# A change to a kernel

A Trainium2 kernel in Tile. Each change is traced through the code before it is run; then its result is given, and at the end why.

## The inputs

From the reference program:

~~~python
D_MODEL = 2048
BATCH = 1
SEQ = 256
DEPTH = 1
D_MIX = D_MODEL
C_CONV = D_MIX // 2
HEAD_DIM = 64
N_HEADS = (D_MIX - C_CONV) // HEAD_DIM
N_KV = 2
GROUP = N_HEADS // N_KV
ATTN_W = N_HEADS * HEAD_DIM
KV_W = N_KV * HEAD_DIM
CONV_WIDTH = 31
WINDOW = 128
BLOCK = 128
LN_EPS = 1e-5
NEG_INF = -1e30
DEEPNORM_ALPHA = (2 * DEPTH) ** 0.25
DEEPNORM_BETA = (8 * DEPTH) ** -0.25
SPLIT_SIZES = (C_CONV, C_CONV, C_CONV, ATTN_W, KV_W, KV_W, ATTN_W)
D_IN = sum(SPLIT_SIZES)
SPLIT_POINTS = tuple(int(p) for p in np.cumsum(SPLIT_SIZES)[:-1])
DEPTH_2 = 2
N_A_LAYERS = DEPTH_2 // 2
N_B_LAYERS = DEPTH_2 - N_A_LAYERS
HEAD_DIM_2 = 128
N_HEADS_2 = D_MODEL // HEAD_DIM_2
N_KV_A = 4
GROUP_A = N_HEADS_2 // N_KV_A
IDX_HEADS = 16
IDX_DIM = 64
INDEX_TOPK = 256
PLE_DIM = 256
ROPE_THETA = 10000.0
A_BLOCK = 64
B_BLOCK = 128
DN_ALPHA = (2 * DEPTH_2) ** 0.25
DN_BETA = (8 * DEPTH_2) ** -0.25
ATTN_W_2 = N_HEADS_2 * HEAD_DIM_2
KV_W_A = N_KV_A * HEAD_DIM_2
NEG_BIG = -1e30
def setup_inputs(seed=0):
    out = dict(first_inputs(seed))
    for name, value in second_inputs(seed + 1).items():
        if name != "x":
            out[name + "_2"] = value
    return out
def setup_inputs(seed=0):
    import zlib
    import numpy as np
    out = dict(_drawn_inputs(seed))
    spreads = {}
    factors = {'b_in': 8.0,
     'conv_b': 8.0,
     'conv_ln_g': 4.219,
     'conv_ln_b': 24.898,
     'sinks': 58.457,
     'b_out': 3.775,
     'ln_b': 3.309}
    for name, (base, spread) in spreads.items():
        noise = np.random.default_rng([zlib.crc32(name.encode()), seed]).standard_normal(out[name].shape)
        drawn = base * np.exp(spread * noise) if base else spread * noise
        out[name] = __import__('jax').numpy.asarray(drawn.astype(out[name].dtype))
    for name, factor in factors.items():
        out[name] = (out[name] * factor).astype(out[name].dtype)
    return out
~~~

## The kernel

This version passes the check below.

~~~python
import math
from collections import deque
from contextlib import ExitStack
import numpy as np
import concourse.bass as bass
import concourse.tile as tile
from concourse import mybir
from concourse._compat import with_exitstack
from concourse.masks import make_identity
F32 = mybir.dt.float32
F32R = mybir.dt.float32r
I32 = mybir.dt.int32
AF = mybir.ActivationFunctionType
ALU = mybir.AluOpType
AX = mybir.AxisListType
P = 128
S = 256
D = 2048
KT = D // P
NB = D // 512
EPS = 1e-5
ALPHA1 = 2.0 ** 0.25
ALPHA2 = math.sqrt(2.0)
TAPS = 31
CONV_RATE = 4
BIG = 1e30
THETA = 10000.0
KPG = 2
LOW = tuple(range(8))
HIGH = tuple(range(8, 16))
ALL = tuple(range(16))
def _c(start, n):
    return ((start, n),)
CV, CG, CT, QQ, KK, VV, AG = 0, 1024, 2048, 3072, 4096, 4224, 4352
def _pairs(base, j):
    return tuple(r for i in range(4 * j, 4 * j + 4) for r in ((base + 64 * i, 64), (base + 512 + 64 * i, 64)))
CHUNKS_1 = {
    **{f"vg{c}": ((CV + 256 * c, 256), (CG + 256 * c, 256)) for c in range(4)},
    "kv": _c(KK, 256),
    "q0": _pairs(QQ, 0),
    "ag0": _pairs(AG, 0),
    "q1": _pairs(QQ, 1),
    "ag1": _pairs(AG, 1),
    "cg0": _c(CT, 512),
    "cg1": _c(CT + 512, 512),
}
CHUNKS_1 = {key: (ranges, ALL) for key, ranges in CHUNKS_1.items()}
CHUNKS_O1 = {f"{h}{c}": (_c(512 * c, 512), k) for h, k in (("a", HIGH), ("c", LOW)) for c in range(4)}
QI, WI, KI = 5120, 6144, 6160
CHUNKS_2 = {
    "i0": (_c(QI, 384), ALL),
    "i1": (_c(QI + 384, 384), ALL),
    "i2": ((*_c(QI + 768, 256), (WI, 16), (KI, 64)), ALL),
    "k": (_c(2048, 512), ALL),
    "v": (_c(2560, 512), ALL),
    **{f"{n}{c}": (_c(o + 512 * c, 512), ALL) for c in range(4) for n, o in (("q", 0), ("g", 3072))},
}
CHUNKS_SQ = {f"{c}": (_c(512 * c, 512), ALL) for c in range(4)}
CHUNKS_PLE = {f"{c}": (_c(512 * c, 512), (0, 1)) for c in range(4)}
CHUNKS_KV = {f"{n}{c}": (_c(o + 512 * c, 512), ALL) for c in range(4) for n, o in (("k", 0), ("v", 2048))}
CHUNKS_QB = {f"{n}{c}": (_c(o + 512 * c, 512), ALL) for c in range(4) for n, o in (("q", 0), ("g", 2048))}
STREAMS = {
    "w_in": CHUNKS_1,
    "w_out": CHUNKS_O1,
    "w_in_a_2": CHUNKS_2,
    "w_out_a_2": CHUNKS_SQ,
    "w_ple0": CHUNKS_PLE,
    "w_gate0": CHUNKS_SQ,
    "w_kv_b_2": CHUNKS_KV,
    "w_q_b_2": CHUNKS_QB,
    "w_out_b_2": CHUNKS_SQ,
    "w_ple1": CHUNKS_PLE,
    "w_gate1": CHUNKS_SQ,
}
def _cols(ranges):
    return sum(n for _, n in ranges)
def _column_tiles(chunks):
    out, at = {}, 0
    for key, (ranges, _) in chunks.items():
        out[key] = at
        at += _cols(ranges) // P
    return out
def _offsets(chunks):
    out, at = {}, 0
    for key, (ranges, kts) in chunks.items():
        out[key] = at
        at += _cols(ranges) * P * len(kts)
    return out, at
class Side:
    def __init__(self):
        self.lanes = {}
    def add(self, gen, rate=1, lane="main"):
        self.lanes.setdefault(lane, deque()).append([gen, rate])
    def _step(self, q):
        gen, rate = q[0]
        for _ in range(rate):
            try:
                next(gen)
            except StopIteration:
                q.popleft()
                return
    def pump(self):
        for q in self.lanes.values():
            if q:
                self._step(q)
    def drain(self, lane=None):
        for name, q in self.lanes.items():
            while q and lane in (None, name):
                self._step(q)
@with_exitstack
def tile_net(ctx: ExitStack, tc: tile.TileContext, t: dict, out: bass.AP):
    nc = tc.nc
    ctx.enter_context(nc.allow_low_precision("operands split into exact parts"))
    const = ctx.enter_context(tc.tile_pool(name="const", bufs=1))
    units = ctx.enter_context(tc.tile_pool(name="units", bufs=30))
    half = ctx.enter_context(tc.tile_pool(name="half", bufs=11))
    wraw = ctx.enter_context(tc.tile_pool(name="wraw", bufs=4))
    whi = ctx.enter_context(tc.tile_pool(name="whi", bufs=4))
    wlo = ctx.enter_context(tc.tile_pool(name="wlo", bufs=4))
    small = ctx.enter_context(tc.tile_pool(name="small", bufs=4))
    acc = ctx.enter_context(tc.tile_pool(name="acc", bufs=4, space=bass.MemoryType.PSUM))
    aux = ctx.enter_context(tc.tile_pool(name="aux", bufs=4, space=bass.MemoryType.PSUM))
    side = Side()
    offsets = {name: _offsets(chunks)[0] for name, chunks in STREAMS.items()}
    count = [0]
    def uid(s):
        count[0] += 1
        return f"{s}_{count[0]}"
    def unit(shape=(P, 2, 512), dt=F32):
        return units.tile(list(shape), dt, tag="u", name=uid("u"))
    def short(shape=(P, 384), dt=F32):
        return half.tile(list(shape), dt, tag="h", name=uid("h"))
    def bank(name, n=512):
        return aux.tile([P, n], F32, tag="aux", name=uid(name))
    ident = const.tile([P, P], F32, name="ident")
    make_identity(nc, ident)
    identr = const.tile([P, P], F32R, name="identr")
    nc.vector.tensor_copy(identr, ident)
    eps = const.tile([P, 1], F32, name="eps")
    nc.vector.memset(eps, EPS)
    ones_mean = const.tile([P, P], F32, name="ones_mean")
    nc.vector.memset(ones_mean, 1.0 / 1024.0)
    mask1 = const.tile([P, 384], F32, name="mask1")
    nc.gpsimd.memset(mask1, 0.0)
    def keep(ap, base, cm, step, op, fill):
        nc.gpsimd.affine_select(
            out=ap, in_=ap, pattern=[[step, ap.shape[-1]]], compare_op=op, fill=fill, base=base,
            channel_multiplier=cm,
        )
    keep(mask1[:, 0:128], 0, 1, -1, ALU.is_ge, -BIG)
    keep(mask1[:, 128:256], 0, -1, 1, ALU.is_gt, -BIG)
    keep(mask1[:, 256:384], 0, 1, -1, ALU.is_ge, -BIG)
    mask2 = const.tile([P, 384], F32, name="mask2")
    nc.gpsimd.memset(mask2, -BIG)
    keep(mask2[:, 0:128], 0, 1, -1, ALU.is_ge, -2 * BIG)
    keep(mask2[:, 256:384], 0, 1, -1, ALU.is_ge, -2 * BIG)
    m3f = short((P, P))
    nc.gpsimd.memset(m3f, 0.0)
    keep(m3f, 0, -1, 1, ALU.is_gt, -BIG)
    mask3 = const.tile([P, P], F32R, name="mask3")
    nc.vector.tensor_copy(mask3, m3f)
    trif = short((P, P))
    nc.gpsimd.memset(trif, -1.0)
    negones = const.tile([P, P], F32R, name="negones")
    nc.vector.tensor_copy(negones, trif)
    keep(trif, 0, 1, -1, ALU.is_ge, 0.0)
    negtri = const.tile([P, P], F32R, name="negtri")
    nc.vector.tensor_copy(negtri, trif)
    def split_w(raw, n):
        hi = whi.tile([P, KPG * n], F32R, tag="hi", name=uid("whi"))
        lo = wlo.tile([P, KPG * n], F32R, tag="lo", name=uid("wlo"))
        nc.scalar.copy(hi, raw)
        nc.vector.tensor_tensor(lo, raw, hi.bitcast(F32), ALU.subtract)
        return hi, lo
    def granules(stream, key, events):
        ranges, kts = STREAMS[stream][key]
        n = _cols(ranges)
        src = t[stream]
        at = offsets[stream][key]
        for g in range(0, len(kts), KPG):
            if events and g in events:
                events[g]()
            raw = wraw.tile([P, KPG * n], F32, tag="raw", name=uid("raw"))
            nc.sync.dma_start(
                raw,
                bass.AP(tensor=src.tensor, offset=src.offset + at, ap=[[KPG * n, P], [1, KPG * n]]),
            )
            at += P * KPG * n
            hi, lo = split_w(raw, n)
            for j in range(KPG):
                ws = slice(j * n, (j + 1) * n)
                yield kts[g + j], g + j == 0, g + j == len(kts) - 1, hi[:, ws], lo[:, ws]
            side.pump()
    def gemm(stream, key, act, events=None):
        n = _cols(STREAMS[stream][key][0])
        ps = [acc.tile([P, 512], F32, tag="acc", name=uid("acc")) for _ in range(2)]
        for kt, first, last, wh, wl in granules(stream, key, events):
            for tt in range(2):
                ah, al = act(kt, slice(tt * P, (tt + 1) * P))
                o = ps[tt][:, :n]
                nc.tensor.matmul(o, ah, wh, start=first, stop=False)
                nc.tensor.matmul(o, ah, wl, start=False, stop=False)
                nc.tensor.matmul(o, al, wh, start=False, stop=last)
        return [p[:, :n] for p in ps]
    def gemm_T(stream, key, act):
        nf = _cols(STREAMS[stream][key][0]) // P
        ps = [acc.tile([P, 2, S], F32, tag="acc", name=uid("acc")) for _ in range(nf // 2)]
        for kt, first, last, wh, wl in granules(stream, key, None):
            ah, al = act(kt, slice(0, S))
            for f in range(nf):
                o = ps[f // 2][:, f % 2, :]
                fs = slice(f * P, (f + 1) * P)
                nc.tensor.matmul(o, wh[:, fs], ah, start=first and f % 2 == 0, stop=False)
                nc.tensor.matmul(o, wh[:, fs], al, start=False, stop=False)
                nc.tensor.matmul(o, wl[:, fs], ah, start=False, stop=last and f % 2 == 1)
        return ps
    class Act:
        def __init__(self, kts=ALL):
            quarters = sorted({kt // 4 for kt in kts})
            self.hi = {q: unit((P, 4, S), F32R) for q in quarters}
            self.lo = {q: unit((P, 4, S), F32R) for q in quarters}
        def __call__(self, kt, s):
            q, k = divmod(kt, 4)
            return self.hi[q][:, k, s], self.lo[q][:, k, s]
        def put(self, kt, n, src):
            q, k = divmod(kt, 4)
            hi, lo = self.hi[q][:, k:k + n, :], self.lo[q][:, k:k + n, :]
            nc.scalar.copy(hi, src)
            nc.vector.tensor_tensor(lo, src, hi.bitcast(F32), ALU.subtract)
    def transposes(blocks):
        pt = bank("pt")
        for i, b in enumerate(blocks):
            nc.tensor.transpose(pt[:, i * P:(i + 1) * P], b, ident)
        return pt
    def transpose_into(act, kt, nat, f0, n=2):
        blocks = [nat[:, tt, f0 + k * P:f0 + (k + 1) * P] for k in range(n) for tt in range(2)]
        pt = transposes(blocks)
        act.put(kt, n, pt[:, :n * S].rearrange("p (k s) -> p k s", k=n))
    def turn_T(dst, nat, blocks):
        for k in range(0, blocks, 2):
            m = min(2, blocks - k)
            pt = transposes([nat[:, tt, (k + i) * P:(k + i + 1) * P] for i in range(m) for tt in range(2)])
            nc.scalar.copy(dst[:, k:k + m, :], pt[:, :m * S].rearrange("p (k s) -> p k s", k=m))
    def row(src, at, n):
        r = short((P, n))
        nc.sync.dma_start(
            r, bass.AP(tensor=src.tensor, offset=src.offset + at, ap=[[0, P], [1, n]])
        )
        return r
    def rsqrt(out_, var, new):
        l, r, h = new(), new(), new()
        nc.scalar.activation(l, var, AF.Ln, bias=eps)
        nc.scalar.activation(r, l, AF.Exp, scale=-0.5)
        nc.vector.tensor_scalar(h, var, EPS, -0.5, ALU.add, ALU.mult)
        nc.vector.tensor_tensor(l, r, r, ALU.mult)
        nc.vector.tensor_tensor(l, l, h, ALU.mult)
        nc.vector.scalar_tensor_tensor(out_, l, 1.5, r, ALU.add, ALU.mult)
    class Norm:
        def __init__(self, z, g, b, at):
            self.z, self.g, self.b, self.at = z, g, b, at
            self.stats = [small.tile([P, NB, 6], F32, tag=f"st{tt}", name=uid("st"), bufs=1) for tt in range(2)]
        def stat(self, tt, c):
            nc.vector.bn_stats(self.stats[tt][:, c, :], self.z[c][:, tt, :])
        def rows(self):
            self.gr = [row(self.g, self.at + c * 512, 512) for c in range(2)]
            self.br = [row(self.b, self.at + c * 512, 512) for c in range(2)]
        def apply(self, act):
            mv, rs = [], []
            for tt in range(2):
                m = small.tile([P, 2], F32, tag=f"mv{tt}", name=uid("mv"), bufs=1)
                nc.vector.bn_aggr(m, self.stats[tt])
                r = small.tile([P, 1], F32, tag=f"rs{tt}", name=uid("rs"), bufs=1)
                rsqrt(r, m[:, 1:2], lambda: small.tile([P, 1], F32, tag="nt", name=uid("nt"), bufs=6))
                mv.append(m)
                rs.append(r)
            for c in range(NB):
                if c < 2:
                    g, b = self.gr[c], self.br[c]
                else:
                    g = row(self.g, self.at + c * 512, 512)
                    b = row(self.b, self.at + c * 512, 512)
                for tt in range(2):
                    zz = self.z[c][:, tt, :]
                    nc.vector.scalar_tensor_tensor(zz, zz, mv[tt][:, 0:1], g, ALU.subtract, ALU.mult)
                    nc.vector.scalar_tensor_tensor(zz, zz, rs[tt], b, ALU.mult, ALU.add)
                for k in range(0, 4, 2):
                    transpose_into(act, c * 4 + k, self.z[c], k * P)
    xact = Act()
    for q in range(4):
        raw = unit((P, 4, S))
        for k in range(0, 4, 2):
            nc.sync.dma_start(raw[:, k:k + 2, :], t["xT"][:, 4 * q + k:4 * q + k + 2, :])
            xact.put(4 * q + k, 2, raw[:, k:k + 2, :])
    convw = const.tile([P, 8, TAPS], F32, name="convw")
    nc.gpsimd.dma_start(convw, t["conv_w"])
    convp = const.tile([P, 3, 8], F32, name="convp")
    nc.gpsimd.dma_start(convp, t["conv_p"])
    sink = const.tile([P, 16], F32, name="sink")
    nc.gpsimd.dma_start(sink, bass.AP(tensor=t["sinks"].tensor, offset=t["sinks"].offset, ap=[[0, P], [1, 16]]))
    nsink = const.tile([P, 16], F32, name="nsink")
    nc.vector.tensor_scalar(nsink, sink, -1.0, None, ALU.mult)
    tiles1 = _column_tiles(CHUNKS_1)
    bias1 = const.tile([P, 42], F32, name="bias1")
    nc.gpsimd.dma_start(bias1, t["b_in"])
    def projected(key, out_, func, skip=0):
        ps = gemm_T("w_in", key, xact)
        for f in range(skip, 2 * len(ps)):
            b = tiles1[key] + f
            nc.scalar.activation(out_[:, f - skip, :], ps[f // 2][:, f % 2, :], func, bias=bias1[:, b:b + 1])
        return ps
    hT = [unit((P, 4, S)) for _ in range(2)]
    cacc = [unit((P, 4, S)) for _ in range(2)]
    def conv(ct):
        h, o = hT[ct // 4][:, ct % 4, :], cacc[ct // 4][:, ct % 4, :]
        for d in range(TAPS):
            w = convw[:, ct, TAPS - 1 - d:TAPS - d]
            if d == 0:
                nc.vector.tensor_scalar(o, h, w, convp[:, 0, ct:ct + 1], ALU.mult, ALU.add)
            else:
                nc.vector.scalar_tensor_tensor(o[:, d:], h[:, :S - d], w, o[:, d:], ALU.mult, ALU.add)
            yield
    def glu(c):
        sg = short((P, 2, S))
        ps = projected(f"vg{c}", sg, AF.Sigmoid, 2)
        for f in range(2):
            ct, b = 2 * c + f, tiles1[f"vg{c}"] + f
            nc.vector.scalar_tensor_tensor(
                hT[ct // 4][:, ct % 4, :], ps[0][:, f, :], bias1[:, b:b + 1], sg[:, f, :], ALU.add, ALU.mult
            )
            side.add(conv(ct), CONV_RATE, "conv")
    QUERIES = (slice(0, 128), slice(128, 384))
    def soften(heads, mask, scale):
        n = len(heads)
        sc = unit((P, n, 384))
        negm = small.tile([P, n, 2], F32, tag="negm", name=uid("negm"))
        den = small.tile([P, n, 2], F32, tag="den", name=uid("den"))
        for i, (q, k, h) in enumerate(heads):
            ps = bank("s", 384)
            nc.tensor.matmul(ps[:, 0:128], q[:, 0:128], k[:, 0:128], start=True, stop=True)
            nc.tensor.matmul(ps[:, 128:384], q[:, 128:256], k, start=True, stop=True)
            for tt, cs in enumerate(QUERIES):
                nc.vector.tensor_tensor_reduce(
                    sc[:, i, cs], ps[:, cs], mask[:, cs], -scale, 3e38 if h is None else nsink[:, h:h + 1],
                    ALU.add, ALU.min, negm[:, i, tt:tt + 1],
                )
        yield
        es = small.tile([P, n, 2], F32, tag="es", name=uid("es"))
        for i, (q, k, h) in enumerate(heads):
            for tt, cs in enumerate(QUERIES):
                nc.scalar.activation(
                    sc[:, i, cs], sc[:, i, cs], AF.Exp, bias=negm[:, i, tt:tt + 1], scale=-1.0,
                    accum_out=den[:, i, tt:tt + 1],
                )
            if h is not None:
                nc.scalar.activation(es[:, i, :], negm[:, i, :], AF.Exp, bias=sink[:, h:h + 1])
        if heads[0][2] is not None:
            nc.vector.tensor_tensor(den, den, es, ALU.add)
        nc.vector.reciprocal(den, den)
        for i in range(n):
            for tt, cs in enumerate(QUERIES):
                nc.vector.tensor_scalar(sc[:, i, cs], sc[:, i, cs], den[:, i, tt:tt + 1], None, ALU.mult)
        yield
        out_ = []
        for i in range(n):
            pt = bank("pT", 384)
            for b in range(3):
                nc.tensor.transpose(pt[:, b * P:(b + 1) * P], sc[:, i, b * P:(b + 1) * P], ident)
            pb = short()
            nc.scalar.copy(pb, pt)
            out_.append(pb)
        yield out_
    def weigh(o, v, p, first=True, last=True):
        nc.tensor.matmul(o, v[0], p[:, 0:256], start=first, stop=False)
        nc.tensor.matmul(o[:, 128:256], v[1], p[:, 256:384], start=False, stop=last)
    def gate_into(act, kt, n, o, gate):
        y = short((P, n, S))
        nc.vector.tensor_tensor(y, o, gate, ALU.mult)
        act.put(kt, n, y)
    yact = Act(HIGH)
    qT = [unit((P, 4, S)) for _ in range(2)]
    kvT = short((P, 2, S))
    v1 = short((P, 2, P))
    sagT = {}
    def attn1(i):
        rows = (slice(0, 64), slice(64, 128))
        gen = soften([(qT[i // 4][r, i % 4, :], kvT[r, 0, :], 8 * j + i) for j, r in enumerate(rows)], mask1, 0.125)
        for probs in gen:
            yield
        while i // 4 not in sagT:
            yield
        po = bank("o1", S)
        for r, p in zip(rows, probs):
            weigh(po[r, :], [v1[:, tt, r] for tt in range(2)], p)
        gate_into(yact, 8 + i, 1, po.rearrange("p (k s) -> p k s", k=1), sagT[i // 4][:, i % 4:i % 4 + 1, :])
        yield
    cgT = [unit((P, 4, S)) for _ in range(2)]
    def conv_norm():
        pm = bank("cm", S)
        for ct in range(8):
            nc.tensor.matmul(pm, ones_mean, cacc[ct // 4][:, ct % 4, :], start=ct == 0, stop=ct == 7)
        mean = short((P, S))
        nc.scalar.copy(mean, pm)
        yield
        pv = bank("cv", S)
        for ct in range(8):
            o = cacc[ct // 4][:, ct % 4, :]
            nc.vector.tensor_tensor(o, o, mean, ALU.subtract)
            sq = short((P, S))
            nc.scalar.activation(sq, o, AF.Square)
            nc.tensor.matmul(pv, ones_mean, sq, start=ct == 0, stop=ct == 7)
            if ct % 4 == 3:
                yield
        var = short((P, S))
        nc.scalar.copy(var, pv)
        rs = short((P, S))
        rsqrt(rs, var, lambda: short((P, S)))
        yield
        for ct in range(8):
            o = cacc[ct // 4][:, ct % 4, :]
            nc.vector.tensor_tensor(o, o, rs, ALU.mult)
            nc.scalar.activation(o, o, AF.Silu, bias=convp[:, 2, ct:ct + 1], scale=convp[:, 1, ct:ct + 1])
            nc.vector.tensor_tensor(o, o, cgT[ct // 4][:, ct % 4, :], ALU.mult)
            cact.put(ct, 1, cacc[ct // 4][:, ct % 4:ct % 4 + 1, :])
            if ct % 2:
                yield
    def residual(c):
        for tt in range(2):
            nc.sync.dma_start(z[c][:, tt, :], t["x"][tt * P:(tt + 1) * P, c * 512:(c + 1) * 512])
        br = row(t["b_out"], c * 512, 512)
        for tt in range(2):
            zz = z[c][:, tt, :]
            nc.vector.scalar_tensor_tensor(zz, zz, ALPHA1, br, ALU.mult, ALU.add)
    z = {}
    glu(0)
    glu(1)
    glu(2)
    glu(3)
    projected("kv", kvT, AF.Identity)
    pt = transposes([kvT[:, 1, tt * P:(tt + 1) * P] for tt in range(2)])
    nc.scalar.copy(v1, pt[:, :S].rearrange("p (k s) -> p k s", k=2))
    for j in range(2):
        projected(f"q{j}", qT[j], AF.Identity)
        for i in range(4 * j, 4 * j + 4):
            side.add(attn1(i), 1, "ab"[i % 2])
        sag = unit((P, 4, S))
        projected(f"ag{j}", sag, AF.Silu)
        sagT[j] = sag
    for j in range(2):
        projected(f"cg{j}", cgT[j], AF.Silu)
    cact = Act(LOW)
    side.add(conv_norm(), 1, "conv")
    def y1(kt, s):
        return cact(kt, s) if kt < 8 else yact(kt, s)
    side.drain("a")
    side.drain("b")
    for c in range(NB):
        z[c] = unit()
        residual(c)
        ps = gemm("w_out", f"a{c}", y1)
        for tt in range(2):
            nc.vector.tensor_tensor(z[c][:, tt, :], z[c][:, tt, :], ps[tt], ALU.add)
    side.drain()
    ln = Norm(z, t["ln_g"], t["ln_b"], 0)
    for c in range(NB):
        ps = gemm("w_out", f"c{c}", y1)
        for tt in range(2):
            nc.vector.tensor_tensor(z[c][:, tt, :], z[c][:, tt, :], ps[tt], ALU.add)
            ln.stat(tt, c)
    class Ple:
        def __init__(self, i):
            self.i = i
            raw = short((P, 2, S))
            nc.sync.dma_start(raw, t["pT"][i])
            self.hi = short((P, 2, S), F32R)
            self.lo = short((P, 2, S), F32R)
            nc.scalar.copy(self.hi, raw)
            nc.vector.tensor_tensor(self.lo, raw, self.hi.bitcast(F32), ALU.subtract)
            self.o = {}
        def act(self, kt, s):
            return self.hi[:, kt, s], self.lo[:, kt, s]
        def chunk(self, c):
            ps = gemm(f"w_ple{self.i}", str(c), self.act)
            self.o[c] = unit()
            for tt in range(2):
                nc.scalar.copy(self.o[c][:, tt, :], ps[tt])
    def block_end(i, yact, w_out, pre, final):
        ln = Norm(z, t["ln_g_2"], t["ln_b_2"], i * D)
        for c in range(NB):
            ps = gemm(w_out, str(c), yact, {12: side.drain} if c == 0 else None)
            if c == NB - 1:
                ln.rows()
            for tt in range(2):
                nc.vector.scalar_tensor_tensor(z[c][:, tt, :], z[c][:, tt, :], ALPHA2, ps[tt], ALU.mult, ALU.add)
                ln.stat(tt, c)
        for c in pre:
            ple[i].chunk(c)
        nact = Act()
        ln.apply(nact)
        xn = None if final else Act()
        for c in range(NB):
            cs = slice(c * 512, (c + 1) * 512)
            ps = gemm(f"w_gate{i}", str(c), nact)
            for tt in range(2):
                sg = short((P, 512))
                zz = z[c][:, tt, :]
                nc.scalar.activation(sg, ps[tt], AF.Sigmoid)
                nc.vector.tensor_tensor(sg, sg, ple[i].o[c][:, tt, :], ALU.mult)
                nc.vector.tensor_tensor(zz, zz, sg, ALU.add)
                if final:
                    nc.sync.dma_start(out[tt * P:(tt + 1) * P, cs], zz)
            if not final:
                for k in range(0, 4, 2):
                    transpose_into(xn, c * 4 + k, z[c], k * P)
        return xn
    ple = {}
    ple[0] = Ple(0)
    ln.rows()
    ple[0].chunk(0)
    ple[0].chunk(1)
    posi = const.tile([P, 2], I32, name="posi")
    nc.gpsimd.dma_start(posi, t["pos"])
    posf = const.tile([P, 2], F32, name="posf")
    nc.vector.tensor_copy(posf, posi)
    inv = short((P, 64))
    nc.gpsimd.dma_start(inv, t["inv"])
    ang = short((P, 2, 64))
    turn = short((P, 2, 64))
    for tt in range(2):
        nc.vector.tensor_scalar(ang[:, tt, :], inv, posf[:, tt:tt + 1], None, ALU.mult)
    MAGIC = 12582912.0
    nc.vector.tensor_scalar(turn, ang, 1.0 / (2 * math.pi), MAGIC, ALU.mult, ALU.add)
    nc.vector.tensor_scalar(turn, turn, MAGIC, None, ALU.subtract)
    C1 = 6.28125
    C2 = round((2 * math.pi - C1) * 2 ** 20) / 2 ** 20
    C3 = 2 * math.pi - C1 - C2
    for cc in (C1, C2, C3):
        nc.vector.scalar_tensor_tensor(ang, turn, -cc, ang, ALU.mult, ALU.add)
    LIM = 3.1415925
    nc.vector.tensor_scalar(ang, ang, -LIM, LIM, ALU.max, ALU.min)
    cos = const.tile([P, 2, 64], F32, name="cos")
    sin = const.tile([P, 2, 2, 64], F32, name="sin")
    halfpi = const.tile([P, 1], F32, name="halfpi")
    nc.vector.memset(halfpi, math.pi / 2)
    nc.scalar.activation(sin[:, :, 1, :], ang, AF.Sin)
    nc.scalar.activation(turn, ang, AF.Abs)
    nc.scalar.activation(cos, turn, AF.Sin, bias=halfpi, scale=-1.0)
    nc.vector.tensor_scalar(sin[:, :, 0, :], sin[:, :, 1, :], -1.0, None, ALU.mult)
    cosi = const.tile([P, 2, 32], F32, name="cosi")
    sini = const.tile([P, 2, 2, 32], F32, name="sini")
    nc.vector.tensor_copy(cosi, cos[:, :, 0:64:2])
    nc.vector.tensor_copy(sini, sin[:, :, :, 0:64:2])
    def rope(dst, src, tt, heads, hd):
        cs, sn = (cos, sin) if hd == 64 else (cosi, sini)
        x = src.rearrange("p (h r d) -> p h r d", r=2, d=hd)
        o = dst.rearrange("p (h r d) -> p h r d", r=2, d=hd)
        w = short((P, heads, 2, hd))
        nc.vector.tensor_tensor(
            o, x, cs[:, tt, :].unsqueeze(1).unsqueeze(1).broadcast_to([P, heads, 2, hd]), ALU.mult
        )
        for r in range(2):
            nc.vector.tensor_tensor(
                w[:, :, r, :], x[:, :, 1 - r, :],
                sn[:, tt, r, :].unsqueeze(1).broadcast_to([P, heads, hd]), ALU.mult,
            )
        nc.vector.tensor_tensor(o, o, w, ALU.add)
    xact = Act()
    ln.apply(xact)
    qiT = [unit((P, 3, S)), unit((P, 3, S)), unit((P, 2, S))]
    kiT = const.tile([P, S], F32, name="kiT")
    wi = const.tile([P, 2, 16], F32, name="wi")
    idx, work, bias2 = short(), short(), short()
    for c, heads in ((0, 6), (1, 6), (2, 4)):
        ps = gemm("w_in_a_2", f"i{c}", xact)
        nat = unit((P, 2, heads * 64))
        for tt in range(2):
            rope(nat[:, tt, :], ps[tt][:, :heads * 64], tt, heads, 32)
        turn_T(qiT[c], nat, heads // 2)
        if c == 2:
            kd = short((P, 2, 128))
            for tt in range(2):
                nc.vector.tensor_scalar(wi[:, tt, :], ps[tt][:, 256:272], 1.0 / 32.0, None, ALU.mult)
                rope(kd[:, tt, 0:64], ps[tt][:, 272:336], tt, 1, 32)
                nc.vector.tensor_copy(kd[:, tt, 64:128], kd[:, tt, 0:64])
            pt = transposes([kd[:, tt, :] for tt in range(2)])
            nc.scalar.copy(kiT, pt[:, :S])
    def index():
        for h in range(16):
            rows = slice(64 * (h % 2), 64 * (h % 2) + 64)
            ps = bank("ix", 384)
            qh = qiT[h // 2 // 3][:, h // 2 % 3, :]
            nc.tensor.matmul(ps[:, 0:128], qh[rows, 0:128], kiT[rows, 0:128], start=True, stop=True)
            nc.tensor.matmul(ps[:, 128:384], qh[rows, 128:256], kiT[rows, :], start=True, stop=True)
            r = short()
            nc.scalar.activation(r, ps, AF.Relu)
            for tt, cs in ((0, slice(0, 128)), (1, slice(128, 384))):
                w = wi[:, tt, h:h + 1]
                if h == 0:
                    nc.vector.tensor_scalar(idx[:, cs], r[:, cs], w, None, ALU.mult)
                else:
                    nc.vector.scalar_tensor_tensor(idx[:, cs], r[:, cs], w, idx[:, cs], ALU.mult, ALU.add)
            if h % 2:
                yield
        keep(idx[:, 0:128], 0, 1, -1, ALU.is_ge, -BIG)
        keep(idx[:, 256:384], 0, 1, -1, ALU.is_ge, -BIG)
        nc.vector.tensor_copy(work, idx)
        for r in range(8):
            for cs in (slice(0, 128), slice(128, 384)):
                m8 = small.tile([P, 8], F32, tag="m8", name=uid("m8"))
                nc.vector.max(m8, work[:, cs])
                nc.vector.match_replace(out=work[:, cs], in_to_replace=m8, in_values=work[:, cs], imm_value=-3e38)
            if r % 2:
                yield
        nc.vector.tensor_tensor(work, work, idx, ALU.not_equal)
        nc.vector.scalar_tensor_tensor(bias2, work, BIG, mask2, ALU.mult, ALU.add)
        yield
    side.add(index())
    kT2 = unit((P, 4, S))
    ps = gemm("w_in_a_2", "k", xact)
    nat = unit()
    for tt in range(2):
        rope(nat[:, tt, :], ps[tt], tt, 4, 64)
    turn_T(kT2, nat, 4)
    v2 = unit()
    ps = gemm("w_in_a_2", "v", xact)
    for tt in range(2):
        nc.scalar.copy(v2[:, tt, :], ps[tt])
    yact = Act()
    SCALE2 = 128.0 ** -0.5
    def attn2(qT2, c, heads, sgT):
        gen = soften([(qT2[:, h, :], kT2[:, c, :], None) for h in heads], bias2, SCALE2)
        for probs in gen:
            yield
        while c not in sgT:
            yield
        po = bank("o2").rearrange("p (k s) -> p k s", k=2)
        for i, p in enumerate(probs):
            weigh(po[:, i, :], [v2[:, tt, c * P:(c + 1) * P] for tt in range(2)], p, i == 0, i == 1)
        gate_into(yact, 4 * c + heads[0], 2, po, sgT[c][:, heads[0]:heads[0] + 2, :])
        yield
    def silu_chunk(stream, key, act):
        ps = gemm_T(stream, key, act)
        sg = unit((P, 4, S))
        for f in range(2):
            nc.scalar.activation(sg[:, 2 * f:2 * f + 2, :], ps[f], AF.Silu)
        return sg
    sgT = {}
    for c in range(4):
        ps = gemm("w_in_a_2", f"q{c}", xact)
        nat = unit()
        for tt in range(2):
            rope(nat[:, tt, :], ps[tt], tt, 4, 64)
        qT2 = unit((P, 4, S))
        turn_T(qT2, nat, 4)
        side.add(attn2(qT2, c, (0, 1), sgT), 1, "a")
        side.add(attn2(qT2, c, (2, 3), sgT), 1, "b")
        sgT[c] = silu_chunk("w_in_a_2", f"g{c}", xact)
    xact = block_end(0, yact, "w_out_a_2", (2, 3), False)
    yact = Act()
    def attn3(qT3, kT3, c, heads, v3, sgT):
        zs, ws = [], []
        for h in heads:
            zz = bank("z", 384)
            nc.tensor.matmul(zz[:, 0:256], kT3[:, h, 0:128], qT3[:, h, :], start=True, stop=False)
            nc.tensor.matmul(zz[:, 256:384], kT3[:, h, 128:256], qT3[:, h, 128:256], start=False, stop=False)
            nc.tensor.matmul(zz[:, 0:128], identr, mask3, start=False, stop=False)
            nc.tensor.matmul(zz[:, 256:384], identr, mask3, start=False, stop=True)
            e, sp = short(), short()
            sh, sl = short(dt=F32R), short(dt=F32R)
            nc.scalar.activation(e, zz, AF.Abs)
            nc.scalar.activation(e, e, AF.Exp, scale=-1.0)
            nc.scalar.activation(e, e, AF.Ln, bias=1.0)
            nc.vector.scalar_tensor_tensor(sp, zz, 0.0, e, ALU.max, ALU.add)
            nc.scalar.copy(sh, sp)
            nc.vector.tensor_tensor(sl, sp, sh.bitcast(F32), ALU.subtract)
            zs.append((zz, sh, sl))
            yield
        for zz, sh, sl in zs:
            for j, s in enumerate((sh, sl)):
                nc.tensor.matmul(zz, negtri, s, start=False, stop=False, skip_group_check=True)
                nc.tensor.matmul(zz[:, 128:256], negones, s[:, 256:384], start=False, stop=j == 1, skip_group_check=True)
            w = short()
            nc.scalar.activation(w, zz, AF.Exp)
            ws.append(w)
            yield
        while c not in sgT:
            yield
        po = bank("o3").rearrange("p (k s) -> p k s", k=2)
        for i, (h, w) in enumerate(zip(heads, ws)):
            weigh(po[:, i, :], [v3[c][:, tt, h * P:(h + 1) * P] for tt in range(2)], w, i == 0, i == 1)
        gate_into(yact, 4 * c + heads[0], 2, po, sgT[c][:, heads[0]:heads[0] + 2, :])
        yield
    sgT, v3 = {}, {}
    for c in range(4):
        kq = []
        for stream, name in (("w_kv_b_2", "k"), ("w_q_b_2", "q")):
            ps = gemm_T(stream, f"{name}{c}", xact)
            dst = unit((P, 4, S))
            for f in range(2):
                if name == "q":
                    nc.scalar.activation(dst[:, 2 * f:2 * f + 2, :], ps[f], AF.Copy, scale=SCALE2)
                else:
                    nc.scalar.copy(dst[:, 2 * f:2 * f + 2, :], ps[f])
            kq.append(dst)
        side.add(attn3(kq[1], kq[0], c, (0, 1), v3, sgT), 1, "a")
        side.add(attn3(kq[1], kq[0], c, (2, 3), v3, sgT), 1, "b")
        ps = gemm("w_kv_b_2", f"v{c}", xact)
        vv = unit()
        for tt in range(2):
            nc.scalar.copy(vv[:, tt, :], ps[tt])
        v3[c] = vv
        sgT[c] = silu_chunk("w_q_b_2", f"g{c}", xact)
    ple[1] = Ple(1)
    block_end(1, yact, "w_out_b_2", range(4), True)
def _pack(w, chunks):
    parts = []
    for ranges, kts in chunks.values():
        n = _cols(ranges)
        a = np.concatenate([w[:, s:s + m] for s, m in ranges], axis=1) if len(ranges) > 1 else w[:, ranges[0][0]:ranges[0][0] + n]
        a = a.reshape(-1, P, n)[list(kts)]
        a = a.reshape(len(kts) // KPG, KPG, P, n).transpose(0, 2, 1, 3)
        parts.append(np.ascontiguousarray(a).reshape(-1))
    return np.concatenate(parts)
def _y_rows():
    return np.concatenate([np.arange(1024)] + [
        np.arange(1024 + 64 * h, 1088 + 64 * h) for i in range(8) for h in (i, 8 + i)
    ])
def _layout(i):
    i = {k: np.asarray(v) for k, v in i.items()}
    mats = {
        "w_in": i["w_in"][0],
        "w_out": i["w_out"][0][_y_rows()],
        "w_in_a_2": i["w_in_a_2"][0],
        "w_out_a_2": i["w_out_a_2"][0],
        "w_ple0": i["w_ple_2"][0],
        "w_ple1": i["w_ple_2"][1],
        "w_gate0": i["w_ple_gate_2"][0],
        "w_gate1": i["w_ple_gate_2"][1],
        "w_kv_b_2": i["w_kv_b_2"],
        "w_q_b_2": i["w_q_b_2"][0],
        "w_out_b_2": i["w_out_b_2"][0],
    }
    a = {name: _pack(mats[name], chunks) for name, chunks in STREAMS.items()}
    a["x"] = i["x"][0]
    a["xT"] = i["x"][0].T.reshape(KT, P, S).transpose(1, 0, 2)
    a["pT"] = i["p_2"][:, 0].transpose(0, 2, 1).reshape(2, 2, P, S).transpose(0, 2, 1, 3)
    a["conv_w"] = i["conv_w"][0].T.reshape(8, P, TAPS).transpose(1, 0, 2)
    a["conv_p"] = np.stack([i[n][0].reshape(8, P).T for n in ("conv_b", "conv_ln_g", "conv_ln_b")], axis=1)
    b = i["b_in"][0]
    a["b_in"] = np.concatenate([b[s:s + n] for r, _ in CHUNKS_1.values() for s, n in r]).reshape(-1, P).T
    for n in ("sinks", "b_out", "ln_g", "ln_b"):
        a[n] = i[n][0]
    a["ln_g_2"] = i["ln_g_2"].reshape(-1)
    a["ln_b_2"] = i["ln_b_2"].reshape(-1)
    a["pos"] = i["positions_2"][0].reshape(2, P).T
    a["inv"] = np.tile((THETA ** (-np.arange(64) / 64)).astype(np.float32), (P, 1))
    return {k: np.ascontiguousarray(v) for k, v in a.items()}
def kernel(**inputs):
    import concourse.bacc as bacc
    from concourse.bass_utils import run_bass_kernel_spmd
    arrays = _layout(inputs)
    nc = bacc.Bacc("TRN2", target_bir_lowering=False, num_devices=1)
    t = {
        n: nc.dram_tensor(f"in_{n}", a.shape, mybir.dt.from_np(a.dtype), kind="ExternalInput").ap()
        for n, a in arrays.items()
    }
    out = nc.dram_tensor("out", (S, D), F32, kind="ExternalOutput").ap()
    with tile.TileContext(nc) as tc:
        tile_net(tc, t, out)
    r = run_bass_kernel_spmd(nc, [{f"in_{n}": a for n, a in arrays.items()}], core_ids=[0])
    return r.results[0]["out"].reshape(1, S, D)
~~~

## The check

Each version is built for the chip and then run in the instruction-level simulator with its race detector on. The run must end, and the outputs must be finite and agree with the reference within bounds. A version can fail by a data race, a semaphore race, a deadlock, NaN or inf, wrong values, a read of memory that it has not written, or a refusal by the build. The simulator fills memory that was never written with NaN and refuses most reads of bytes that still belong to an earlier tile. Tile gives a tile its slot at its first write; tiles of one tag take their slots in the order in which the code first writes them, while other ready work may be reordered; a deadlock over slots is found when the kernel is built.

## Change 1, to the kernel above

~~~diff
--- before.py
+++ after.py
@@ -22,10 +22,9 @@
 ALPHA1 = 2.0 ** 0.25
 ALPHA2 = math.sqrt(2.0)
 TAPS = 31
-CONV_RATE = 4
+CONV_RATE = 3
 BIG = 1e30
 THETA = 10000.0
-KPG = 2
 LOW = tuple(range(8))
 HIGH = tuple(range(8, 16))
 ALL = tuple(range(16))
@@ -74,6 +73,8 @@
 }
 def _cols(ranges):
     return sum(n for _, n in ranges)
+def _group(ranges, kts):
+    return min(len(kts), 4 if _cols(ranges) <= 256 else 2)
 def _column_tiles(chunks):
     out, at = {}, 0
     for key, (ranges, _) in chunks.items():
@@ -89,6 +90,7 @@
 class Side:
     def __init__(self):
         self.lanes = {}
+        self.tick = 0
     def add(self, gen, rate=1, lane="main"):
         self.lanes.setdefault(lane, deque()).append([gen, rate])
     def _step(self, q):
@@ -99,9 +101,14 @@
             except StopIteration:
                 q.popleft()
                 return
-    def pump(self):
-        for q in self.lanes.values():
-            if q:
+    def pump(self, lane=None):
+        if lane:
+            if self.lanes.get(lane):
+                self._step(self.lanes[lane])
+            return
+        self.tick += 1
+        for name, q in self.lanes.items():
+            if q and name != "conv" and (name not in "ab" or (self.tick % 2 == 0) == (name == "a")):
                 self._step(q)
     def drain(self, lane=None):
         for name, q in self.lanes.items():
@@ -166,30 +173,30 @@
     keep(trif, 0, 1, -1, ALU.is_ge, 0.0)
     negtri = const.tile([P, P], F32R, name="negtri")
     nc.vector.tensor_copy(negtri, trif)
-    def split_w(raw, n):
-        hi = whi.tile([P, KPG * n], F32R, tag="hi", name=uid("whi"))
-        lo = wlo.tile([P, KPG * n], F32R, tag="lo", name=uid("wlo"))
-        nc.scalar.copy(hi, raw)
-        nc.vector.tensor_tensor(lo, raw, hi.bitcast(F32), ALU.subtract)
-        return hi, lo
     def granules(stream, key, events):
         ranges, kts = STREAMS[stream][key]
         n = _cols(ranges)
         src = t[stream]
         at = offsets[stream][key]
-        for g in range(0, len(kts), KPG):
+        kpg = _group(ranges, kts)
+        for g in range(0, len(kts), kpg):
             if events and g in events:
                 events[g]()
-            raw = wraw.tile([P, KPG * n], F32, tag="raw", name=uid("raw"))
+            raw = wraw.tile([P, kpg * n], F32, tag="raw", name=uid("raw"))
             nc.sync.dma_start(
                 raw,
-                bass.AP(tensor=src.tensor, offset=src.offset + at, ap=[[KPG * n, P], [1, KPG * n]]),
+                bass.AP(tensor=src.tensor, offset=src.offset + at, ap=[[kpg * n, P], [1, kpg * n]]),
             )
-            at += P * KPG * n
-            hi, lo = split_w(raw, n)
-            for j in range(KPG):
+            at += P * kpg * n
+            hi = whi.tile([P, kpg * n], F32R, tag="hi", name=uid("whi"))
+            lo = wlo.tile([P, kpg * n], F32R, tag="lo", name=uid("wlo"))
+            nc.scalar.copy(hi, raw)
+            pace = nc.vector.tensor_tensor(lo, raw, hi.bitcast(F32), ALU.subtract)
+            for j in range(kpg):
                 ws = slice(j * n, (j + 1) * n)
                 yield kts[g + j], g + j == 0, g + j == len(kts) - 1, hi[:, ws], lo[:, ws]
+            with tc.issue_after(pace.ins):
+                side.pump("conv")
             side.pump()
     def gemm(stream, key, act, events=None):
         n = _cols(STREAMS[stream][key][0])
@@ -247,6 +254,8 @@
             r, bass.AP(tensor=src.tensor, offset=src.offset + at, ap=[[0, P], [1, n]])
         )
         return r
+    def log_exp_table():
+        tc.keep_in_program_order(nc.scalar.preload_act_table_set("natural_log_exp_and_others"))
     def rsqrt(out_, var, new):
         l, r, h = new(), new(), new()
         nc.scalar.activation(l, var, AF.Ln, bias=eps)
@@ -395,6 +404,7 @@
         yield
     cgT = [unit((P, 4, S)) for _ in range(2)]
     def conv_norm():
+        log_exp_table()
         pm = bank("cm", S)
         for ct in range(8):
             nc.tensor.matmul(pm, ones_mean, cacc[ct // 4][:, ct % 4, :], start=ct == 0, stop=ct == 7)
@@ -463,6 +473,8 @@
     ln = Norm(z, t["ln_g"], t["ln_b"], 0)
     for c in range(NB):
         ps = gemm("w_out", f"c{c}", y1)
+        if c == NB - 1:
+            log_exp_table()
         for tt in range(2):
             nc.vector.tensor_tensor(z[c][:, tt, :], z[c][:, tt, :], ps[tt], ALU.add)
             ln.stat(tt, c)
@@ -488,6 +500,7 @@
         for c in range(NB):
             ps = gemm(w_out, str(c), yact, {12: side.drain} if c == 0 else None)
             if c == NB - 1:
+                log_exp_table()
                 ln.rows()
             for tt in range(2):
                 nc.vector.scalar_tensor_tensor(z[c][:, tt, :], z[c][:, tt, :], ALPHA2, ps[tt], ALU.mult, ALU.add)
@@ -612,8 +625,10 @@
                 yield
         nc.vector.tensor_tensor(work, work, idx, ALU.not_equal)
         nc.vector.scalar_tensor_tensor(bias2, work, BIG, mask2, ALU.mult, ALU.add)
+        selected.append(True)
         yield
-    side.add(index())
+    selected = []
+    side.add(index(), 1, "index")
     kT2 = unit((P, 4, S))
     ps = gemm("w_in_a_2", "k", xact)
     nat = unit()
@@ -627,6 +642,8 @@
     yact = Act()
     SCALE2 = 128.0 ** -0.5
     def attn2(qT2, c, heads, sgT):
+        while not selected:
+            yield
         gen = soften([(qT2[:, h, :], kT2[:, c, :], None) for h in heads], bias2, SCALE2)
         for probs in gen:
             yield
@@ -690,6 +707,7 @@
         gate_into(yact, 4 * c + heads[0], 2, po, sgT[c][:, heads[0]:heads[0] + 2, :])
         yield
     sgT, v3 = {}, {}
+    log_exp_table()
     for c in range(4):
         kq = []
         for stream, name in (("w_kv_b_2", "k"), ("w_q_b_2", "q")):
@@ -709,6 +727,7 @@
             nc.scalar.copy(vv[:, tt, :], ps[tt])
         v3[c] = vv
         sgT[c] = silu_chunk("w_q_b_2", f"g{c}", xact)
+        log_exp_table()
     ple[1] = Ple(1)
     block_end(1, yact, "w_out_b_2", range(4), True)
 def _pack(w, chunks):
@@ -717,7 +736,8 @@
         n = _cols(ranges)
         a = np.concatenate([w[:, s:s + m] for s, m in ranges], axis=1) if len(ranges) > 1 else w[:, ranges[0][0]:ranges[0][0] + n]
         a = a.reshape(-1, P, n)[list(kts)]
-        a = a.reshape(len(kts) // KPG, KPG, P, n).transpose(0, 2, 1, 3)
+        kpg = _group(ranges, kts)
+        a = a.reshape(len(kts) // kpg, kpg, P, n).transpose(0, 2, 1, 3)
         parts.append(np.ascontiguousarray(a).reshape(-1))
     return np.concatenate(parts)
 def _y_rows():
~~~

### Trace

**1. Hunks in order.**
- `CONV_RATE` 4 to 3, `KPG` removed.
- `_group`: 4 k-tiles per granule when a chunk has at most 256 columns, else 2.
- `Side.tick`, `pump(lane)`: "conv" is pumped separately; lane "a" steps on even ticks, "b" on odd.
- `granules`: split inlined, tags raw/hi/lo sized `kpg * n`, conv pump under `issue_after(pace.ins)`.
- - `log_exp_table`: ScalarE table preload, called in `conv_norm`, twice before norms, and before and in the layer-3 loop.
- `index()` moves to lane "index" and sets `selected`; `attn2` yields until then.
- `_pack` uses `_group`.

**2. Granule size.** Only "kv" (256 columns) gets kpg 4: 1024 fp32, equal to 2 × 512, so the tags keep their size. The ple chunks have n = 512 and two k-tiles, so kpg 2. `_pack` and `granules` call the same `_group`, and the offsets `_cols * P * len(kts)` do not depend on it. Event key 12 is still hit with step 2. Layouts agree.

**3. Conv lane.** At rate 3, `conv` takes 10 pumps of 3 taps, then an 11th with tap 30 and StopIteration. Eight channels take 88 pumps. Pumps start in vg1: vg1–3 give 24, kv 4, q0, ag0, q1, ag1 32 (60), cg0, cg1 16 (76), a0–a3 4 each (92). Conv ends at pump 88, the end of a2. `conv_norm` runs in a3: three steps, then three, then three, then one plus StopIteration (1 + 2 + 1 + 4 = 8 yields, so it ends in the third pump). `cgT` and `cact` exist by then, and `side.drain()` precedes the c-chunks. `cact` is written before it is read.

**4. Lanes in layer 1.** Ticks: vg0–3 32, kv 36, q0 44. `attn1` takes next 1–3 for the yields of `soften`, next 4 for weigh and gate, next 5 for StopIteration. During ag0 (ticks 45–52) each lane gets 4 steps; next 4 spins because `sagT[0]` is absent. Each lane holds 4 generators of about 5 steps plus one spin, 21 steps. Ticks 45–84 give 20 per lane, and `side.drain("a")`, `side.drain("b")` finish them before `yact` is read. Banks in `soften` and `po` are written and consumed within one step.

**5. Index lane.** `"index" not in "ab"` is true, so it steps on every tick. It needs 8 + 4 + 1 steps: k gives 8 ticks, v gives the other 5, so `selected` is set in v's fifth granule. `bias2` is written before any `attn2` is added, and the guard never spins.

**6. Drain in layer 2.** `attn2` takes 5 steps. Per c there are 16 ticks (g{c}, q{c+1}), 8 per lane. For c = 3: g3 gives 4 steps (the 4th spins), then `sgT[3]` is set. In w_out_a chunk 0, the pumps after g = 0 and g = 2 give both lanes their gate step. `yact` kt 12–15 is first read after `{12: side.drain}`. Earlier c are complete.

**7. Layer 3 progress.** `attn3` takes steps 1–2 (z banks, softplus), 3–4 (cumulative sum, Exp), 5 (weigh; needs `sgT[c]`), 6 (stop). After the add, v{c} gives 4 steps per lane, g{c} gives 4 spins, and k{c+1} gives gate and stop. `v3[c]` is set before step 5. For c = 3 the gate lands in w_out_b chunk 0 at ticks 1–2, before kt 12.

**8. Do the aux slots (4 banks) cycle?** Order: zA0, zB0, zA1, zB1 (or B first), all four live until their Exp in steps 3–4, which are traced without needing another aux bank. `po` comes later. The earlier pair's `po` banks were consumed in k{c}. In layer 3 no transposes occur until `block_end`. Four live of four fits.

**9. Do the `half` slots (11) cycle in layer 3?** Each step 1 or 2 writes e, sp, sh, sl. e and sp die within the step, while sh and sl live until step 3 or 4. After three such steps 6 are held; the fourth peaks at 6 + 4 = 10. Steps 3–4 write w after the matmuls release sh and sl. The w tiles of c−1 are gone by k{c}. For c = 3, four w tiles are held when `Ple(1)` writes raw, hi, lo: 7, plus y. `ln.rows()` adds 4 to hi and lo only. The peak of 10 is under 11.

**10. `half` in layer 1.** kvT and v1 are held through the last `attn1`. Each lane holds 2 pb plus y: 2 + 4 + 1 = 7. `conv_norm` now runs after the attention drain: mean, sq, var, rs, l, r, h, plus br of `residual(3)`, at most 8. In layer 2 the held tiles are Ple hi and lo, bias2, 4 pb and rope's w or y: about 9.

**11. `units` (30), layer 1.** At a0–a3: yact 4, cacc 2, hT[1] until a2, cgT 2, z up to 4, cact 4, and xact released after cg1: under 20. At cg1: xact 8, hT 2, cacc 2, qT 2, sag 2, cgT 2, yact 4, sc 2 = 24. Layer 2 at c = 3: xact 8, z 4, ple 2, kT2, v2, yact 8, nat, qT2, sc 2, sg: q3's nat follows the gates of c = 2, so the sum is 8 + 4 + 2 + 2 + 6 + 1 + 1 + 2 + 1 = 27, with the last yact pair bringing it to at most 29 and nat and sc freed by then. Layer 3: xact 8, z 4, yact 8, k, q, v, sg and the previous v, sg: at most 26.

**12. Can `issue_after` form a cycle?** It adds same-engine edges from conv-lane VectorE instructions to `pace`, which is traced earlier. `pace` needs its raw DMA, the ScalarE copy and a lo slot freed by matmuls four granules back. Those matmuls need acc banks evacuated by earlier-traced instructions. All edges point backwards in trace order, so no cycle arises. `drain` issues without the wrapper.

**13. Table preloads.** The definitions of `preload_act_table_set`, `keep_in_program_order` and the `.ins` attribute are left out. The Trainium skill, "ScalarE: Activation LUTs", lists `natural_log_exp_and_others` as a shipped set. It warns that a function missing from the active set gives a wrong result without a fault, and says a back-end pass normally places a load before each activation needing one. The neighbours include Silu, Sigmoid and Sin after a preload; they rely on a load being placed before them. The preload touches no tile. One call sits inside the `issue_after` block, where only VectorE instructions get edges.

**14. Weighing.** Layout, write-before-read and slot counts all close. The tightest places are the four aux banks and 10 of 11 `half` slots in `attn3`. The riskiest new access is the read of `bias2` in `attn2` across lanes, closed by `while not selected: yield`. The remaining doubt is a build refusal or slot cycle around the program-ordered preloads, which no printed line shows. The forecast is a pass.

Verdict before the run: it passes the check (chance of passing: 77 in 100).

### Result

The version passed the check.

## Why change 1 passed

A near version read memory that it had not written, or went out of bounds:

~~~text
RuntimeError: Attempt to read data for sbuf tensor h_616_4380 (id: 552) accessed memory that's potentially conflicting with
  - h_780_5204 (line 134, id: 686)
~~~

From that version to this one (the hunks that bear on the fault; 11 others are left out):

~~~diff
--- before.py
+++ after.py
@@ -101,8 +102,12 @@
                 q.popleft()
                 return
-    def pump(self):
+    def pump(self, lane=None):
+        if lane:
+            if self.lanes.get(lane):
+                self._step(self.lanes[lane])
+            return
         self.tick += 1
         for name, q in self.lanes.items():
-            if q and (name == "conv" or (self.tick % 2 == 0) == (name == "a")):
+            if q and name != "conv" and (name not in "ab" or (self.tick % 2 == 0) == (name == "a")):
                 self._step(q)
     def drain(self, lane=None):
@@ -615,6 +626,8 @@
         nc.vector.tensor_tensor(work, work, idx, ALU.not_equal)
         nc.vector.scalar_tensor_tensor(bias2, work, BIG, mask2, ALU.mult, ALU.add)
+        selected.append(True)
         yield
-    side.add(index())
+    selected = []
+    side.add(index(), 1, "index")
     kT2 = unit((P, 4, S))
     ps = gemm("w_in_a_2", "k", xact)
@@ -630,4 +643,6 @@
     SCALE2 = 128.0 ** -0.5
     def attn2(qT2, c, heads, sgT):
+        while not selected:
+            yield
         gen = soften([(qT2[:, h, :], kT2[:, c, :], None) for h in heads], bias2, SCALE2)
         for probs in gen:
~~~

The riskiest place is the read of `bias2` in `soften`, called from `attn2`. `index()` writes it on its 13th step, after 8 + 4 yields. The rule is the checker's: a tile gets its slot at its first write, so a read traced earlier finds another tile's bytes or memory that was never written.

In the near version `side.add(index())` used lane "main". The condition `name == "conv" or (self.tick % 2 == 0) == (name == "a")` steps that lane on odd ticks only. The chunks k, v and q0 give 8 ticks each, 24 in all, so `index()` had made 12 steps when `attn2` was added. On the first tick of g0 either "a" steps and "main" does not, or "b" steps ahead of "main", which entered `lanes` later. Both ways `mask[:, cs]` is read before `scalar_tensor_tensor(bias2, work, BIG, mask2, ...)` is traced. Counting the `uid` calls as the kernel before the change makes them, with "kv" in eight granules, gives number 616 to `bias2`, which matches `h_616_4380`; `h_780_5204` is a later `short` tile holding those bytes.

The passing version uses lane "index", and `name not in "ab"` steps it on every tick. The write is traced at tick 13 of the 16 in k and v. `while not selected: yield` is a second guard that never spins at these counts. The kernel before the change was safe because every pump stepped every lane. No run on a chip is shown.

The trace in hindsight. Step 5 decided it: 8 + 4 + 1 steps, finished in v's fifth granule, before any `attn2` is added.

Step 3 is false in stepping `conv_norm` three at a time and in ending it in the third pump. `side.add(conv_norm(), 1, "conv")` gives it rate 1, so the four pumps of a3 take four of its 8 yields, and `side.drain()` traces the rest, every `cact.put` included. The step's conclusion, that `cact` is written before it is read, holds through that drain.

Step 14 credits `while not selected: yield`. By step 5 the order already comes from `name not in "ab"` with lane "index", and the guard is a backup.

Step 13 rested on left-out definitions. The result settles that the preloads build, cause no slot cycle, and leave simulator values within bounds. It also settles the slot doubts of steps 8 to 11.

To carry over. When a change alters how often interleaved generators are stepped while the kernel is traced, recount for every lane, default-named ones included, the step at which a shared tile is first written against the step at which another lane first reads it.
